# A change to a kernel

A Trainium2 kernel in raw Bass. Each change is traced through the code before it is run; then its result is given, and at the end why.

## The inputs

From the reference program:

~~~python
D_MODEL = 1024
BATCH = 1
SEQ = 512
DEPTH = 1
DEC_BATCH = 8
DEC_SEQ = 8
PAST_LEN = 4096
PAGE_SIZE = 128
RET_HEADS = 4
RET_DK = 128
RET_DV = 128
GLA_HEADS = 4
GLA_DK = 64
GLA_DV = 128
GLA_GATE_RANK = 16
GLA_GATE_NORM = 16.0
CHUNK = 64
ROPE_BASE = 10000.0
N_EXPERTS = 64
TOP_K = 8
N_GROUPS = 8
TOPK_GROUPS = 4
EXPERT_FF = 256
SHARED_FF = 256
ROUTED_SCALE = 2.5
MOE_BLOCK = 128
EPS = 1e-6
RET_QK_W = RET_HEADS * RET_DK
RET_V_W = RET_HEADS * RET_DV
GLA_QK_W = GLA_HEADS * GLA_DK
GLA_V_W = GLA_HEADS * GLA_DV
MIX_W = RET_V_W + GLA_V_W
IN_WIDTHS = (RET_QK_W, RET_QK_W, RET_V_W, RET_V_W,
             GLA_QK_W, GLA_QK_W, GLA_V_W, GLA_V_W, GLA_GATE_RANK)
IN_W = sum(IN_WIDTHS)
IN_SPLITS = tuple(int(s) for s in np.cumsum(IN_WIDTHS)[:-1])
kernel_name = "hybrid_retention_gla_moe_step"
_drawn_inputs = setup_inputs
def setup_inputs(seed: int = 0) -> dict:
    key = jax.random.key(seed)
    ks = jax.random.split(key, 32)
    f32 = jnp.float32
    def nrm(k, shape, scale):
        return jax.random.normal(k, shape, f32) * scale
    L = DEPTH
    D = D_MODEL
    return {
        "x_prompt": nrm(ks[0], (BATCH, SEQ, D), 1.0),
        "x_sample": nrm(ks[1], (DEC_BATCH, DEC_SEQ, D), 1.0),
        "state_ret": nrm(ks[2], (L, DEC_BATCH, RET_HEADS, RET_DK, RET_DV), 0.5),
        "state_gla": nrm(ks[3], (L, DEC_BATCH, GLA_HEADS, GLA_DK, GLA_DV), 1.0),
        "c_prompt": nrm(ks[4], (BATCH, D), 1.0),
        "c_sample": nrm(ks[5], (DEC_BATCH, D), 1.0),
        "w_ada": nrm(ks[6], (L, D, 6 * D), 0.2 * D ** -0.5),
        "b_ada": nrm(ks[7], (L, 6 * D), 0.02),
        "norm_pre_mix": 1.0 + nrm(ks[8], (L, D), 0.05),
        "norm_post_mix": 1.0 + nrm(ks[9], (L, D), 0.05),
        "norm_pre_ffn": 1.0 + nrm(ks[10], (L, D), 0.05),
        "norm_post_ffn": 1.0 + nrm(ks[11], (L, D), 0.05),
        "w_in": nrm(ks[12], (L, D, IN_W), D ** -0.5),
        "gla_gate_up": nrm(ks[13], (L, GLA_GATE_RANK, GLA_QK_W), GLA_GATE_RANK ** -0.5),
        "gla_gate_bias": nrm(ks[14], (L, GLA_QK_W), 0.1),
        "ret_norm_w": 1.0 + nrm(ks[15], (L, RET_HEADS, RET_DV), 0.05),
        "ret_norm_b": nrm(ks[16], (L, RET_HEADS, RET_DV), 0.02),
        "gla_norm_w": 1.0 + nrm(ks[17], (L, GLA_HEADS, GLA_DV), 0.05),
        "w_out": nrm(ks[18], (L, MIX_W, D), MIX_W ** -0.5),
        "w_router": nrm(ks[19], (L, D, N_EXPERTS), D ** -0.5),
        "router_bias": nrm(ks[20], (L, N_EXPERTS), 0.01),
        "w_exp_gate": nrm(ks[21], (L, N_EXPERTS, D, EXPERT_FF), D ** -0.5),
        "w_exp_up": nrm(ks[22], (L, N_EXPERTS, D, EXPERT_FF), D ** -0.5),
        "w_exp_down": nrm(ks[23], (L, N_EXPERTS, EXPERT_FF, D), EXPERT_FF ** -0.5),
        "w_sh_gate": nrm(ks[24], (L, D, SHARED_FF), D ** -0.5),
        "w_sh_up": nrm(ks[25], (L, D, SHARED_FF), D ** -0.5),
        "w_sh_down": nrm(ks[26], (L, SHARED_FF, D), SHARED_FF ** -0.5),
    }
def setup_inputs(seed=0):
    import zlib
    import numpy as np
    out = dict(_drawn_inputs(seed))
    spreads = {}
    factors = {'norm_post_mix': 6.328,
     'norm_pre_ffn': 2.808,
     'norm_post_ffn': 8.0,
     'ret_norm_w': 6.888,
     'ret_norm_b': 8.0,
     'gla_norm_w': 5.802}
    for name, (base, spread) in spreads.items():
        noise = np.random.default_rng([zlib.crc32(name.encode()), seed]).standard_normal(out[name].shape)
        drawn = base * np.exp(spread * noise) if base else spread * noise
        out[name] = jnp.asarray(drawn.astype(out[name].dtype))
    for name, factor in factors.items():
        out[name] = (out[name] * factor).astype(out[name].dtype)
    return out
~~~

## The kernel

This version passes the check below. Parts that the changes do not touch are left out, as marked.

~~~python
import concourse.bass as bass
from concourse import mybir
from concourse.alu_op_type import AluOpType as ALU
from contextlib import ExitStack
import numpy as np
F32 = mybir.dt.float32
F32R = mybir.dt.float32r
BF16 = mybir.dt.bfloat16
I32 = mybir.dt.int32
U32 = mybir.dt.uint32
ACT = mybir.ActivationFunctionType
AX = mybir.AxisListType
P = 128
D = 1024
KT = D // P
SEQ, SB, SS = 512, 8, 8
NS = SB * SS
N = SEQ + NS
PT = SEQ // P
NT = PT + 1
ROWS = [P] * PT + [NS]
# ... lines 22 to 32 left out
IN_W = C_GA + RANK
C_GO = C_GQ
E, G, TOPK, TOPG, FF = 64, 8, 8, 4, 256
FK = FF // P
# ... lines 37 to 39 left out
NCOND = 1 + SB
GAMMA = [1.0 - 2.0 ** (-5.0 - h) for h in range(H)]
EMPTY = 8192.0
FAR = 1.0e6
# ... lines 44 to 50 stand in the diff
AHEAD = 5
GATHER_AHEAD = 4
SPLIT = 6
PART = SPLIT // 2
INFO = 6
# ... lines 56 to 73 left out
WORK0 = PROJ0 + NT * IN_W
# ... lines 75 to 77 left out
RING_AT = [WORK0, ST0]
GU_AT = [WORK0, ST0, PROJ0, PROJ0 + NT * D]
W_COLS = (2 * KT * FF, FK * D)
# ... lines 81 to 110 left out
    half = DK // 2
# ... lines 112 to 136 left out
def hybrid_step(nc, x_prompt, x_sample, state_ret, state_gla, c_prompt, c_sample, w_ada, b_ada, norm_pre_mix,
# ... lines 138 to 141 left out
    with ctx:
        def sb(name, shape, dt=F32):
            return ctx.enter_context(nc.sbuf_tensor(name, shape, dt))
        def sem(name):
            return ctx.enter_context(nc.semaphore(name))
        def over_arena(name, at, shape, dt=F32R):
# ... lines 148 to 161 left out
        w_gu = [over_arena(f"w_gu{n}", at, [P, 2, KT, FF], F32) for n, at in enumerate(GU_AT)]
        POS0 = PROJ0 + 10 * D
        pos_tab = over_arena("pos_tab", POS0, [P, MAXC * ECOL * NT], BF16)
        OH0 = POS0 + MAXC * ECOL * NT // 2
        onehot = over_arena("onehot", OH0, [P, 2, NT, T], BF16)
        XT0 = OH0 + NT * T
# ... lines 168 to 171 left out
        def region(at, *dims, rows=P, start=0):
            n = int(np.prod(dims))
            v = arena[start:start + rows, at:at + n]
            if len(dims) == 2:
                return v.rearrange("p (a b) -> p a b", a=dims[0])
            if len(dims) == 3:
                return v.rearrange("p (a b c) -> p a b c", a=dims[0], b=dims[1])
            if len(dims) == 4:
                return v.rearrange("p (a b c d) -> p a b c d", a=dims[0], b=dims[1], c=dims[2])
            return v
        def K(name, rows=P):
            o, n = _consts[name]
            return arena[0:rows, o:o + n]
        ident = K("ident")
        proj = region(PROJ0, NT, IN_W)
        hT = region(HT0, KT, N)
# ... lines 188 to 219 left out
        PR_OFF = [0, 512, 896, 1152]
# ... lines 221 to 241 left out
        shared = region(PROJ0 + 5 * D, NT, D)
        x_raw = region(XT0 + 4 * SPLIT * T, 2, 2, T)
        HB0 = XT0 + 4 * SPLIT * T + 4 * T
        h2_buf = region(HB0, 2, D)
        w_sh = region(MOD0, KT, 2 * FF)
        w_sh_down_buf = region(MOD0 + KT * 2 * FF, FK, D)
        assert HB0 + 2 * D <= WORK0
        w_router_buf = sb("w_router_buf", [P, KT, E])
        r_bias = sb("r_bias", [P, E])
        small_at = [_consts["dret"][0]]
        def small(*dims, rows=P):
            at = small_at[0]
# ... lines 254 to 256 left out
        scores, sel, sel2, zeros = small(NT, E), small(E), small(E), small(E)
# ... lines 258 to 260 left out
        taken, taken_far = small(NT, E), small(NT, E)
        weight = region(_consts["dret_s"][0] + 1008, NT, E)
        weight_left = region(_consts["dret_s"][0] + 1008 + NT * E, NT, E)
        assert 1008 + 2 * NT * E <= _consts["seq_rows"][0] - _consts["dret_s"][0]
        wsum = small(4)
        blocks_e = small(4, rows=E)
        in_reach = small(P, rows=E)
        rowf = small(5, P, rows=1)
        tab = region(_consts["before"][0] + P, 4, P, rows=1).bitcast(I32)
        act_rows = region(MOD0 + 2 * FK * D + 4 * FK * T, 2, FF)
        silu_g = region(MOD0 + 2 * FK * D + 4 * FK * T + 2 * FF, 2, FF)
        w_dn = [region(a + W_COLS[0], FK, D) for a in RING_AT]
        x_rows = region(HB0, 2, D)
# ... lines 274 to 281 stand in the diff
        row_idx = sb("row_idx", [P, U], I32)
        slot_w = sb("slot_w", [P, U])
        ranks_low = [region(GU_AT[t % 3 if t < 3 else t - 3], 4, D) for t in range(NT)]
        ranks_mid = [region(a, 2, D) for a in (ST0 + D, WORK0 + D, WORK0 + W_COLS[0] + W_COLS[1], HT0, WORK0 + W_COLS[0])]
        ranks_high = [region(a, 2, D) for a in (ST0 + W_COLS[0], MOD0, MOD0 + 2 * D, _consts["dret"][0], HB0)]
        ffn_sum = [region(a, D) for a in (HB0 + 2 * D, POS0, _consts["dret_s"][0], WORK0, ST0)]
        assert HB0 + 3 * D <= WORK0 and POS0 + D <= XT0
        sq2 = region(WORK0 + 8 * D, D)
        bcg2 = [region(WORK0 + 9 * D, D), region(HT0 + 3 * D, D)]
        ps = ctx.enter_context(nc.psum_tensor("ps", [P, 8, 512], F32))
        s_const = sem("consts_in")
        s_cond = sem("cond_in")
        s_rows = sem("rows_in")
# ... lines 295 to 368 left out
        s_mt = sem("mix_transposed")
        s_mte = sem("mixT_ready")
        s_wout = sem("w_out_in")
        s_wo = sem("mix_psum")
        s_q1 = sem("mix_square_sum")
        s_r1 = sem("mix_rstd")
        s_x1 = sem("x1_ready")
# ... lines 376 to 378 left out
        s_h2d = [sem("h2_stored0"), sem("h2_stored1")]
        s_h2t = sem("h2_transposed")
        s_h2T = sem("h2T_ready")
        s_lg = sem("logits")
        s_sig = sem("router_scores")
        s_tk = sem("experts_taken")
        s_pos = sem("positions_block_ends_and_table_psum")
        s_blk = sem("block_counts_and_blocks_in_reach")
        s_tab = sem("table_ready")
        s_sgu = sem("shared_gate_up")
        s_ssi = sem("shared_silu")
        s_sm = sem("shared_act")
        s_sht = sem("shared_actT_psum")
        s_shte = sem("shared_actT")
        s_sy = sem("shared_psum")
        s_sye = sem("shared_ready")
        s_wgu = [sem(f"w_gate_up_in{b}") for b in range(U)]
        s_wdn = [sem(f"w_down_in{r}") for r in range(RING)]
# ... lines 397 to 423 left out
        s_yb = [sem(f"rank_rows_in{t}") for t in range(NT)]
        s_add = sem("combined")
        s_q3 = sem("ffn_square_sum")
        s_r3 = sem("ffn_rstd")
# ... lines 428 to 434 stand in the diff
            return a_prompt[0, t * P:(t + 1) * P, :] if t < PT else a_sample.rearrange("b s d -> (b s) d")
        def last_turn(eng):
            return eng.value_load(tab[0:1, 3, 0:1], min_val=-(-MIN_BLOCKS // U) - 1, max_val=-(-MAX_BLOCKS // U) - 1)
        @block.sync
        def _(sp):
# ... lines 440 to 451 left out
            sp.dma_start(mod1_bias.rearrange("p c n -> p (c n)"), b_ada[0:1, 0:2 * D]).then_inc(s_rows, 16)
            sp.dma_start(norm_mix, norm_pre_mix[0:1, :].broadcast_to([P, D])).then_inc(s_rows, 16)
# ... lines 454 to 465 left out
            sp.dma_start(gate_bias[:, :], gla_gate_bias[0:1, :].broadcast_to([P, GK_W])).then_inc(s_small, 16)
            sp.dma_start(w_router_buf[:, :, :], w_router[0].rearrange("(p k) e -> p k e", k=KT)).then_inc(s_small, 16)
            sp.dma_start(r_bias[:, :], router_bias[0:1, :].broadcast_to([P, E])).then_inc(s_small, 16)
# ... lines 469 to 476 left out
            sp.dma_start(mod2_bias.rearrange("p c n -> p (c n)"), b_ada[0:1, 2 * D:6 * D]).then_inc(s_rows, 16)
            for at, w in ((0, norm_post_mix), (2, norm_pre_ffn), (3, norm_post_ffn)):
                sp.dma_start(mod2[:, 2 * at:2 * at + 2].rearrange("p c n -> p (c n)"),
                             w[0:1, :].broadcast_to([NCOND, D])).then_inc(s_rows, 16)
# ... lines 481 to 493 left out
            for n, w in enumerate((ret_norm_w, ret_norm_b, gla_norm_w)):
                sp.dma_start(head_w[:, n], w.rearrange("a h v -> a (h v)").broadcast_to([P, RET_W])).then_inc(s_small, 16)
# ... lines 496 to 511 left out
            sp.dma_start(bc2[:, 0:3].rearrange("p c d -> p (c d)"), mod_rows[0:1, 0:3 * D].broadcast_to([P, 3 * D])).then_inc(s_bc2, 16)
            def load_x_again(t):
                if t >= 2:
                    sp.wait_ge(s_x1, t - 1)
                sp.dma_start(x_buf[0:ROWS[t], t % 2], tok_rows(x_prompt, x_sample, t)).then_inc(s_x[t % 2], 16)
            def store_h2(t):
                sp.wait_ge(s_h2, t + 1)
                sp.dma_start(h2_rows[t * P:t * P + ROWS[t], :], h2_buf[0:ROWS[t], t % 2]).then_inc(s_h2d[t % 2], 16)
            load_x_again(0)
            load_x_again(1)
            for n, w in enumerate((w_sh_gate, w_sh_up)):
                sp.dma_start(w_sh[:, :, n * FF:(n + 1) * FF],
                             w[0].rearrange("(p k) f -> p k f", k=KT)).then_inc(s_rows, 16)
            sp.dma_start(w_sh_down_buf, w_sh_down[0].rearrange("(p k) d -> p k d", k=FK)).then_inc(s_rows, 16)
# ... lines 526 to 535 left out
            for b in range(SB):
                sp.dma_start(bc2[b * SS:(b + 1) * SS, 3:6].rearrange("p c d -> p (c d)"),
                             mod_rows[1 + b:2 + b, 0:3 * D].broadcast_to([SS, 3 * D])).then_inc(s_bc2, 16)
# ... lines 539 to 543 left out
            def load_gate_up(j, b, wait):
                e = sp.value_load(tab[0:1, 2, bass.ds(j, 1)] if not isinstance(j, int) else tab[0:1, 2, j:j + 1],
                                  min_val=0, max_val=E - 1)
                if wait:
                    sp.wait_ge(s_gu, j - U + 1)
                gate = w_exp_gate[0, bass.ds(e, 1)].rearrange("a (p k) f -> (a p) k f", k=KT)
                up = w_exp_up[0, bass.ds(e, 1)].rearrange("a (p k) f -> (a p) k f", k=KT)
                sp.dma_start(w_gu[b][:, 0], gate).then_inc(s_wgu[b], 16)
                sp.dma_start(w_gu[b][:, 1], up).then_inc(s_wgu[b], 16)
            def load_down(j, b, wait):
                e = sp.value_load(tab[0:1, 2, bass.ds(j, 1)] if not isinstance(j, int) else tab[0:1, 2, j:j + 1],
                                  min_val=0, max_val=E - 1)
                if wait:
                    sp.wait_ge(s_dlo, j - RING + 1)
                down = w_exp_down[0, bass.ds(e, 1)].rearrange("a (p k) d -> (a p) k d", k=FK)
# ... lines 559 to 569 stand in the diff
            for rows, buf in kept(N, shared):
                sp.dma_start(rows, buf).then_inc(s_mst, 16)
            sp.wait_ge(s_mst, 32 + 64)
            load_gate_up(3, 3, False)
            sp.dma_start(bcg2[0], mod_rows[0:1, 3 * D:4 * D].broadcast_to([P, D])).then_inc(s_bcg, 16)
            for b in range(SB):
                sp.dma_start(bcg2[1][b * SS:(b + 1) * SS], mod_rows[1 + b:2 + b, 3 * D:4 * D].broadcast_to([SS, D])).then_inc(s_bcg, 16)
# ... lines 577 to 619 left out
            def step(ins):
                steps[0] += 1
                ins.then_inc(s_g, 1)
                g.wait_ge(s_g, steps[0])
# ... lines 624 to 688 left out
        def _(a):
            steps = [0]
            def step(ins):
                steps[0] += 1
                ins.then_inc(s_a, 1)
                a.wait_ge(s_a, steps[0])
# ... lines 695 to 745 left out
            for t in range(NT):
                R = ROWS[t]
                for half in range(2):
                    a.wait_ge(s_rtr, 2 * t + half + 1)
                    a.activation(qkT[:, 4 * half:4 * half + 4, t * P:t * P + R],
                                 ps[:, (2 * t + half) % 4].rearrange("p (k r) -> p k r", k=4)[:, :, 0:R],
                                 ACT.Copy).then_inc(s_qkT, 1)
            for h in range(H):
                a.wait_ge(s_ro, h + 1)
                a.activation(proj[:, 0:PT, C_RQ + h * DV:C_RQ + (h + 1) * DV],
                             ps[:, 6 + h % 2].rearrange("p (t v) -> p t v", t=PT), ACT.Copy).then_inc(s_roe, 1)
                a.wait_ge(s_rso, h + 1)
                a.activation(proj[0:NS, PT, C_RQ + h * DV:C_RQ + (h + 1) * DV], ps[0:NS, 2, 0:DV],
                             ACT.Copy).then_inc(s_rsoe, 1)
            a.wait_ge(s_rst, 1)
            a.activation(ret_out, ps[:, 0].rearrange("p (h v) -> p h v", h=H), ACT.Copy).then_inc(s_rste, 1)
# ... lines 762 to 781 left out
            for t in range(NT):
                R = ROWS[t]
                for n in range(2):
# ... lines 785 to 787 left out
                    a.activation(glT[:, :, n, 0:R], ps[:, 3 + n].rearrange("p (k r) -> p k r", k=4)[:, 0:3, 0:R],
                                 ACT.Copy).then_inc(s_gte, 1)
# ... lines 790 to 802 left out
                a.activation(proj[0:R, t, C_GG:C_GG + RET_W], proj[0:R, t, C_GG:C_GG + RET_W], ACT.Silu).then_inc(s_ng, 1)
            for t in range(NT):
                R = ROWS[t]
                for half in range(2):
                    a.wait_ge(s_mt, 2 * t + half + 1)
                    a.activation(hT[:, 4 * half:4 * half + 4, t * P:t * P + R],
                                 ps[:, 4 + half].rearrange("p (k r) -> p k r", k=4)[:, :, 0:R],
                                 ACT.Copy).then_inc(s_mte, 1)
            def mix_squares(t):
                R = ROWS[t]
                a.wait_ge(s_wo, t + 1)
# ... lines 814 to 817 left out
            def x1_squares(t):
                R = ROWS[t]
                a.wait_ge(s_q1, t + 1)
                a.wait_ge(s_x1, t + 1)
                a.activation(sq_junk2[0:R], x1[0:R, t], ACT.Square, accum_out=ss[0:R, 2, t:t + 1]).then_inc(s_q2, 1)
            def h2T_part(t):
                R = ROWS[t]
                for half in range(2):
                    a.wait_ge(s_h2t, 2 * t + half + 1)
# ... lines 827 to 867 stand in the diff
            def x_high(j, b):
                a.wait_ge(s_xt, j + 1)
                a.activation(xT_hi[:, b % 2], ps[:, 4:6, 0:PART * T], ACT.Copy).then_inc(s_xth, 1)
                a.activation(x_raw[:, b % 2], ps[:, 4:6, PART * T:(PART + 1) * T], ACT.Copy).then_inc(s_xtr, 1)
            def gate_up_high(j, b, part, turns):
                a.wait_ge(s_wgu[b % U], 32 * turns)
                if not (isinstance(j, int) and j < RING):
                    a.wait_ge(s_gu, j - RING + 1)
                ks = slice(part * PART, (part + 1) * PART)
                a.activation(gu_hi[b % RING][:, :, ks], w_gu[b % U][:, :, ks], ACT.Copy).then_inc(s_ghi, 1)
            def down_high(j, b, turns):
                a.wait_ge(s_wdn[b % RING], 16 * (turns * 2 + (b % U // RING - 1)))
# ... lines 880 to 891 stand in the diff
            down_high(0, 0, 1)
            gate_up_high(2, 2, 0, 1)
            def turn(i, is_last):
# ... lines 895 to 919 left out
        def _(v):
            steps = [0]
            def step(ins):
                steps[0] += 1
                ins.then_inc(s_v, 1)
                v.wait_ge(s_v, steps[0])
            def mark(ins, s, k):
                ins.then_inc(s, 1)
                v.wait_ge(s, k)
            def hT_low_part(t):
                R = ROWS[t]
                for half in range(2):
                    v.wait_ge(s_hT, 2 * t + half + 1)
                    at = (slice(None), slice(4 * half, 4 * half + 4), slice(t * P, t * P + R))
                    v.tensor_tensor(hT_lo[at], ps[:, 5 + (2 * t + half) % 3].rearrange("p (k r) -> p k r", k=4)[:, :, 0:R],
                                    hT_hi[at].bitcast(F32), ALU.subtract).then_inc(s_hTl, 1)
            def low_part(g, b):
                v.wait_ge(s_whi, g + 1)
                v.tensor_tensor(w_lo[b][:, :, :], w_in_buf, w_hi[b][:, :, :].bitcast(F32), ALU.subtract).then_inc(s_wlo, 1)
# ... lines 939 to 954 left out
            v.wait_ge(s_rows, 32)
# ... lines 956 to 1151 left out
            def residual(t):
# ... lines 1153 to 1161 left out
                mark(v.tensor_tensor(x1[0:R, t], x1[0:R, t], x_buf[0:R, t % 2], ALU.add), s_x1, t + 1)
                v.wait_ge(s_r2, t + 1)
                if t >= 2:
                    v.wait_ge(s_h2t, 2 * (t - 1))
                    v.wait_ge(s_h2d[t % 2], 16 * (t // 2))
                tmp = bc2_tmp[0:R]
                step(v.scalar_tensor_tensor(out=tmp, in0=x1[0:R, t], scalar=rstd[0:R, 2, t:t + 1], in1=bc2[0:R, o + 2],
                                            op0=ALU.mult, op1=ALU.mult))
# ... lines 1170 to 1181 stand in the diff
                for n in range(G):
                    step(v.max(out=top8[0:R, n], in_=se[:, n * 8:(n + 1) * 8]))
                step(v.tensor_tensor(gsc[0:R, TOPG:], top8[0:R, :, 0], top8[0:R, :, 1], ALU.add))
                step(v.max(out=m8[0:R], in_=gsc[0:R]))
                step(v.match_replace(out=gsc2[0:R], in_to_replace=m8[0:R], in_values=gsc[0:R], imm_value=-1.0e30))
                step(v.tensor_tensor(gsc2[0:R, TOPG:], gsc2[0:R, TOPG:], gsc[0:R, TOPG:], ALU.not_equal))
                gm = gsc2[0:R, TOPG:].unsqueeze(2).broadcast_to([R, G, E // G])
                se3 = se.rearrange("p (g n) -> p g n", g=G)
                step(v.tensor_tensor(se3, se3, gm, ALU.mult))
                step(v.tensor_scalar(gsc2[0:R, TOPG:], gsc2[0:R, TOPG:], 1.0e30, -1.0e30, ALU.mult, ALU.add))
                step(v.tensor_tensor(se3, se3, gm, ALU.add))
                step(v.max(out=m8[0:R], in_=se))
                step(v.match_replace(out=sel2[0:R], in_to_replace=m8[0:R], in_values=se, imm_value=-3.0e38))
                tk = taken[0:R, t]
                step(v.tensor_tensor(tk, sel2[0:R], se, ALU.not_equal))
                step(v.tensor_tensor(sel2[0:R], sc, tk, ALU.mult))
                step(v.tensor_reduce(wsum[0:R, 0:1], sel2[0:R], AX.X, ALU.add))
                step(v.reciprocal(wsum[0:R, 1:2], wsum[0:R, 0:1]))
                step(v.tensor_scalar(weight[0:R, t], sel2[0:R], wsum[0:R, 1:2], SCALE, ALU.mult, ALU.mult))
                step(v.tensor_tensor_scan(sel2[0:R], tk, zeros[0:R], 0.0, ALU.add, ALU.add))
                mark(v.tensor_scalar(inf[0:R, 0:E, t, 2], sel2[0:R], -1.0, None, ALU.add), s_tk, t + 1)
            for t in range(NT):
                for i in ((0, 1), (2, 3), (4, 5), (6, 7), ())[t]:
# ... lines 1205 to 1254 stand in the diff
                e = v.value_load(tab[0:1, 1, bass.ds(j, 1)] if not isinstance(j, int) else tab[0:1, 1, j:j + 1],
                                 min_val=0, max_val=E * NT * INFO)
                v.tensor_copy(info[:, b % 2], info_tab[:, bass.ds(e, NT * INFO)]).then_inc(s_oh, 1)
                v.tensor_tensor(onehot[:, b % 2], K("slot_of").unsqueeze(1).broadcast_to([P, NT, T]),
                                pos_tab[:, bass.ds(col, NT)].unsqueeze(2).broadcast_to([P, NT, T]),
                                ALU.is_equal).then_inc(s_oh, 1)
            def slot_info(j, b):
                v.wait_ge(s_info, j + 1)
                at = INFO * j if isinstance(j, int) else j * INFO
                v.tensor_copy(slot_info_kept[0:T, bass.ds(at, INFO)], ps[0:T, 7, 0:INFO]).then_inc(s_kept, 1)
                v.wait_ge(s_kept, j + 1)
                v.scalar_tensor_tensor(out=token_idx[0:T, b:b + 1], in0=slot_info_kept[0:T, bass.ds(at, 1)], scalar=EMPTY,
                                       in1=ps[0:T, 7, 1:2], op0=ALU.add, op1=ALU.add).then_inc(s_idx, 1)
            def row_and_weight(j, b):
                v.wait_ge(s_idx, j + 1)
                at = INFO * j if isinstance(j, int) else j * INFO
                v.tensor_reduce(slot_w[0:T, b:b + 1], slot_info_kept[0:T, bass.ds(at + 3, 3)], AX.X, ALU.add).then_inc(s_wt, 1)
                v.scalar_tensor_tensor(out=row_idx[0:T, b:b + 1], in0=slot_info_kept[0:T, bass.ds(at + 2, 1)], scalar=float(N),
                                       in1=token_idx[0:T, b:b + 1], op0=ALU.mult, op1=ALU.add).then_inc(s_wt, 1)
            def act(j, b):
                v.wait_ge(s_si, j + 1)
                v.tensor_tensor(act_rows[0:T, b % 2].rearrange("q (k p) -> q k p", k=FK),
                                silu_g[0:T, b % 2].rearrange("q (p k) -> q k p", k=FK),
                                ps[0:T, b % 2, FF:2 * FF].rearrange("q (p k) -> q k p", k=FK), ALU.mult).then_inc(s_act, 1)
            def act_T(j, b):
# ... lines 1280 to 1283 left out
                v.tensor_tensor(actT_lo[:, b % 2], raw, actT_hi[:, b % 2].bitcast(F32), ALU.subtract).then_inc(s_ate, 1)
            def down_low(j, b):
                v.wait_ge(s_dhi, j + 1)
                v.tensor_tensor(down_lo[:, :, :], w_dn[b % RING], down_hi[:, :, :].bitcast(F32), ALU.subtract).then_inc(s_dlo, 1)
            def gate_up_low(j, b, part):
                v.wait_ge(s_ghi, j * 2 + (part + 1))
                ks = slice(part * PART, (part + 1) * PART)
                v.tensor_tensor(gu_lo[b % U][:, :, ks], w_gu[b % U][:, :, ks], gu_hi[b % RING][:, :, ks].bitcast(F32),
                                ALU.subtract).then_inc(s_glo, 1)
            def x_low(j, b):
# ... lines 1294 to 1309 stand in the diff
            act_T(0, 0)
            slots(U, U)
            x_low(1, 1)
            down_low(0, 0)
            slot_info(U, 0)
            gate_up_low(2, 2, 0)
# ... lines 1316 to 1371 left out
        def _(pe):
# ... lines 1373 to 1383 left out
            pe.wait_ge(s_rows, 32)
# ... lines 1385 to 1471 left out
            for h in range(H):
# ... lines 1473 to 1489 left out
                for I in range(PT):
                    for J in range(I + 1):
                        at = PR_OFF[J] + (I - J) * P
# ... lines 1493 to 1618 left out
            def out_half(t, half):
                if half == 0:
# ... lines 1621 to 1623 left out
                    if t >= 2:
                        pe.wait_ge(s_x1, t - 1)
                for k in range(KT):
                    o = pe.matmul(ps[0:ROWS[t], 2 * (t % 2) + half], hT[:, k, t * P:t * P + ROWS[t]],
                                  w_out_buf[:, k, half * 512:half * 512 + 512], start=(k == 0), stop=(k == KT - 1))
                if half:
                    o.then_inc(s_wo, 1)
# ... lines 1631 to 1651 stand in the diff
            out_half(0, 0)
            out_half(0, 1)
            state_mm(0)
# ... lines 1655 to 1664 left out
            pe.wait_ge(s_mte, 2 * NT)
            state_mm(5)
            pe.wait_ge(s_gkve, 5)
# ... lines 1668 to 1732 stand in the diff
                    pe.wait_ge(s_idx, j)
                    pe.wait_ge(s_kept, j)
                for t in range(NT):
                    o = pe.matmul(ps[0:T, 7, 0:INFO], onehot[:, b % 2, t], info[:, b % 2, t * INFO:(t + 1) * INFO],
                                  start=(t == 0), stop=(t == NT - 1))
                o.then_inc(s_info, 1)
            def x_transposed(i, b):
                pe.wait_ge(s_xg[b % 2], 16 * (i * (U // 2) + (b // 2 + 1)))
                for k in range(KT):
                    bank, at = (k // PART, k % PART) if k < SPLIT else (k - SPLIT, PART)
                    o = pe.transpose(ps[:, 4 + bank, at * T:(at + 1) * T], x_rows[0:T, b % 2, k * P:(k + 1) * P],
                                     ident[0:T, 0:T])
                o.then_inc(s_xt, 1)
# ... lines 1746 to 1766 left out
            def down_mm(j, b):
# ... lines 1768 to 1770 left out
                for half in range(2):
                    for k in range(FK):
                        for n, (x, w) in enumerate(((actT_hi, down_hi), (actT_hi, down_lo), (actT_lo, down_hi))):
# ... lines 1774 to 1783 stand in the diff
            slot_info(U, U)
            def turn(i, is_last):
                for b in range(U):
                    if not is_last or b + 1 < U:
                        gate_up_mm(i * U + (b + 1), b + 1)
                    if not is_last or b + 2 < U:
                        x_transposed(i, b + 2)
# ... lines 1791 to 1825 left out
~~~

## The check

Each version is built for the chip and then run in the instruction-level simulator with its race detector on. The run must end, and the outputs must be finite and agree with the reference within bounds. A version can fail by a data race, a semaphore race, a deadlock, NaN or inf, wrong values, a read of memory that it has not written, or a refusal by the build. The simulator fills memory that was never written with NaN and refuses most reads of bytes that still belong to an earlier tile.

## Change 1, to the kernel above

~~~diff
--- before.py
+++ after.py
@@ -44,7 +44,7 @@
 T = 112
 MAXC = -(-N // T)
 MAX_BLOCKS = E + N * TOPK // T
-MIN_BLOCKS = -(-N * TOPK // T)
+MIN_BLOCKS = E
 ECOL = E + 1
 U = 4
 RING = 2
@@ -274,8 +274,10 @@
         y_rows = region(_consts["dret"][0], 2, D)
         sh_act = region(XT0, NT, FF)
         sh_silu = region(XT0 + NT * FF, 2, FF)
-        sh_actT = region(XT0 + (NT + 2) * FF, NT, FK, P)
-        assert (2 * NT + 2) * FF <= HB0 - XT0
+        sh_actT = [region(at, FK, P) for at in [HB0 + 2 * D + t * FF for t in range(PT)] + [XT0 + SPLIT // 2 * T]]
+        assert HB0 + 2 * D + PT * FF <= WORK0 and (NT + 2) * FF <= HB0 - XT0
+        chunk_at = sb("chunk_at", [P, MAXC])
+        chunks_used = sb("chunks_used", [E, MAXC])
         info = sb("info", [P, 2, NT * INFO], BF16)
         slot_info_kept = sb("slot_info_kept", [P, INFO * (MAX_BLOCKS + U)])
         token_idx = sb("token_idx", [P, U], I32)
@@ -428,7 +430,9 @@
         s_fin = sem("out_ready")
         s_out = sem("outputs_stored")
         GS_BANK, GO_BANK = (5, 0), (7, 1)
-        SY_BANK = (0, 6)
+        SY_BANK = (0, 2)
+        SGU_BANK = (5, 3)
+        RT_BANK, SHT_BANK = 4, 6
         GKV_BANK = (6, 6, 6, 6, 6, 5, 5, 5)
         block = ctx.enter_context(nc.Block())
         def tok_rows(a_prompt, a_sample, t):
@@ -559,11 +563,13 @@
                 sp.dma_start(w_dn[b % RING], down).then_inc(s_wdn[b % RING], 16)
             for rows, buf in kept(0, x1):
                 sp.dma_start(rows, buf).then_inc(s_mst, 16)
+            sp.wait_ge(s_wo, NT)
+            for n, w in enumerate((w_exp_gate, w_exp_up)):
+                sp.dma_start(w_gu[0][:, n], w[0, 0:1].rearrange("a (p k) f -> (a p) k f", k=KT)).then_inc(s_wgu[0], 16)
+            sp.dma_start(w_dn[0], w_exp_down[0, 0:1].rearrange("a (p k) d -> (a p) k d", k=FK)).then_inc(s_wdn[0], 16)
             sp.wait_ge(s_tab, 1)
-            sp.wait_ge(s_wo, NT)
-            for j in range(RING):
-                load_gate_up(j, j, False)
-                load_down(j, j, False)
+            load_gate_up(1, 1, False)
+            load_down(1, 1, False)
             sp.wait_ge(s_mst, 32 + 32)
             load_gate_up(2, 2, False)
             sp.wait_ge(s_sye, NT)
@@ -827,41 +833,42 @@
                     a.activation(hT[:, 4 * half:4 * half + 4, t * P:t * P + R],
                                  ps[:, 6 + half].rearrange("p (k r) -> p k r", k=4)[:, :, 0:R],
                                  ACT.Copy).then_inc(s_h2T, 1)
+            def router_sigmoid(t):
+                R = ROWS[t]
+                a.wait_ge(s_lg, t + 1)
+                a.activation(scores[0:R, t], ps[0:R, RT_BANK, t * E:(t + 1) * E], ACT.Sigmoid).then_inc(s_sig, 1)
             def shared_silu(t):
                 R = ROWS[t]
-                a.wait_ge(s_lg, t + 1)
-                a.activation(scores[0:R, t], ps[0:R, 6, 0:E], ACT.Sigmoid).then_inc(s_sig, 1)
                 a.wait_ge(s_sgu, t + 1)
                 if t >= 2:
                     a.wait_ge(s_sm, t - 1)
-                a.activation(sh_silu[0:R, t % 2], ps[0:R, 4 + t % 2, 0:FF], ACT.Silu).then_inc(s_ssi, 1)
+                a.activation(sh_silu[0:R, t % 2], ps[0:R, SGU_BANK[t % 2], 0:FF], ACT.Silu).then_inc(s_ssi, 1)
+            def shared_T(t):
+                R = ROWS[t]
+                a.wait_ge(s_sht, t + 1)
+                at = t % 2 * FF
+                a.activation(sh_actT[t][:, :, 0:R], ps[:, SHT_BANK, at:at + FK * P].rearrange("p (k r) -> p k r", k=FK)[:, :, 0:R],
+                             ACT.Copy).then_inc(s_shte, 1)
+            def shared_out(t):
+                R = ROWS[t]
+                a.wait_ge(s_sy, t + 1)
+                a.activation(shared[0:R, t].rearrange("p (c n) -> p c n", c=2), ps[0:R, SY_BANK[t % 2]:SY_BANK[t % 2] + 2],
+                             ACT.Copy).then_inc(s_sye, 1)
             for t in range(NT):
                 mix_squares(t)
                 if t >= 2:
                     h2T_part(t - 2)
                 x1_squares(t)
-                if t >= 3:
-                    shared_silu(t - 3)
+                if t in (2, 3):
+                    router_sigmoid(t - 2)
+            router_sigmoid(2)
+            h2T_part(3)
+            shared_silu(0)
+            router_sigmoid(3)
+            h2T_part(4)
+            router_sigmoid(4)
+            shared_silu(1)
             shared_silu(2)
-            h2T_part(3)
-            shared_silu(3)
-            h2T_part(4)
-            shared_silu(4)
-            def shared_T(t):
-                R = ROWS[t]
-                a.wait_ge(s_sht, t + 1)
-                a.activation(sh_actT[:, t, :, 0:R], ps[:, 2 + t % 2, 0:FK * P].rearrange("p (k r) -> p k r", k=FK)[:, :, 0:R],
-                             ACT.Copy).then_inc(s_shte, 1)
-            def shared_out(t):
-                R = ROWS[t]
-                a.wait_ge(s_sy, t + 1)
-                a.activation(shared[0:R, t].rearrange("p (c n) -> p c n", c=2), ps[0:R, SY_BANK[t % 2]:SY_BANK[t % 2] + 2],
-                             ACT.Copy).then_inc(s_sye, 1)
-            shared_T(0)
-            for t in range(1, NT):
-                shared_T(t)
-                shared_out(t - 1)
-            shared_out(NT - 1)
             def silu(j, b):
                 a.wait_ge(s_gu, j + 1)
                 a.activation(silu_g[0:T, b % 2], ps[0:T, b % 2, 0:FF], ACT.Silu).then_inc(s_si, 1)
@@ -880,12 +887,22 @@
                 if not (isinstance(j, int) and j < 1):
                     a.wait_ge(s_y, j)
                 a.activation(down_hi[:, :, :], w_dn[b % RING], ACT.Copy).then_inc(s_dhi, 1)
-            a.wait_ge(s_tab, 1)
-            a.wait_ge(s_sye, NT)
             gate_up_high(0, 0, 0, 1)
+            shared_T(0)
+            shared_T(1)
+            shared_out(0)
             gate_up_high(0, 0, 1, 1)
+            shared_out(1)
+            shared_T(2)
+            shared_out(2)
+            shared_silu(3)
+            shared_silu(4)
+            shared_T(3)
+            shared_T(4)
+            gate_up_high(1, 1, 0, 1)
+            shared_out(3)
             x_high(0, 0)
-            gate_up_high(1, 1, 0, 1)
+            shared_out(4)
             silu(0, 0)
             gate_up_high(1, 1, 1, 1)
             x_high(1, 1)
@@ -1170,12 +1187,14 @@
                 mark(v.tensor_tensor(h2_buf[0:R, t % 2].rearrange("q (k p) -> q k p", k=KT),
                                      tmp.rearrange("q (p k) -> q k p", k=KT),
                                      bc2[0:R, o + 1].rearrange("q (p k) -> q k p", k=KT), ALU.add), s_h2, t + 1)
-            def route(t):
+            def shared_act(t):
                 R = ROWS[t]
                 v.wait_ge(s_ssi, t + 1)
                 mark(v.tensor_tensor(sh_act[0:R, t].rearrange("q (k p) -> q k p", k=FK),
                                      sh_silu[0:R, t % 2].rearrange("q (p k) -> q k p", k=FK),
-                                     ps[0:R, 4 + t % 2, FF:2 * FF].rearrange("q (p k) -> q k p", k=FK), ALU.mult), s_sm, t + 1)
+                                     ps[0:R, SGU_BANK[t % 2], FF:2 * FF].rearrange("q (p k) -> q k p", k=FK), ALU.mult), s_sm, t + 1)
+            def route(t):
+                R = ROWS[t]
                 v.wait_ge(s_sig, t + 1)
                 sc, se = scores[0:R, t], sel[0:R]
                 step(v.tensor_tensor(se, sc, r_bias[0:R], ALU.add))
@@ -1205,50 +1224,55 @@
                     state_step(i)
                     if i + 1 < 2 * H:
                         v_of_state(i + 1)
+                if t == 1:
+                    v.wait_ge(s_mt, 2 * NT)
+                    step(v.memset(pos_tab[:, :], -FAR))
+                    for c in range(MAXC):
+                        step(v.memset(chunk_at[:, c:c + 1], -float(c * T)))
                 residual(t)
-                if t >= 3:
-                    route(t - 3)
-            for t in range(2, NT):
-                route(t)
+                if t in (2, 3):
+                    route(t - 2)
+            route(2)
+            shared_act(0)
+            route(3)
+            shared_act(1)
+            route(4)
+            shared_act(2)
             piece = [inf[:, 0:E, :, 3 + c].rearrange("p e t -> p t e") for c in range(3)]
+            step(v.tensor_scalar(taken_far[:, :, :], taken[:, :, :], FAR, -FAR, ALU.mult, ALU.add))
             step(v.tensor_copy(piece[0], weight[:, :, :]))
             step(v.tensor_tensor(weight_left[:, :, :], weight[:, :, :], piece[0], ALU.subtract))
+            v.wait_ge(s_pos, 1)
+            cnt, nb = blocks_e[:, 0:1], blocks_e[:, 1:2]
+            step(v.tensor_copy(cnt, ps[0:E, RT_BANK, NT * E:NT * E + 1]))
+            step(v.tensor_scalar(chunks_used[:, 1:], chunk_at[0:E, 1:], cnt, 0.0, ALU.add, ALU.is_gt))
+            step(v.tensor_reduce(nb, chunks_used[:, 1:], AX.X, ALU.add))
+            mark(v.tensor_scalar(nb, nb, 1.0, None, ALU.add), s_blk, 1)
+            step(v.tensor_tensor(taken_far[:, :, :], taken_far[:, :, :],
+                                 ps[:, RT_BANK, 0:NT * E].rearrange("p (t e) -> p t e", t=NT), ALU.add))
+            pt = pos_tab[:, :].rearrange("p (c e t) -> p c e t", c=MAXC, e=ECOL)
             step(v.tensor_copy(piece[1], weight_left[:, :, :]))
-            step(v.tensor_tensor(piece[2], weight_left[:, :, :], piece[1], ALU.subtract))
-            pt = pos_tab[:, :].rearrange("p (c e t) -> p c e t", c=MAXC, e=ECOL)
-            step(v.memset(pos_tab[:, :], -FAR))
-            step(v.tensor_scalar(taken_far[:, :, :], taken[:, :, :], FAR, -FAR, ALU.mult, ALU.add))
-            v.wait_ge(s_pos, 1)
-            step(v.tensor_tensor(taken_far[:, :, :], taken_far[:, :, :],
-                                 ps[:, 4, 0:NT * E].rearrange("p (t e) -> p t e", t=NT), ALU.add))
-            for c in range(MAXC):
-                step(v.tensor_scalar(pt[:, c, 0:E, :].rearrange("p e t -> p t e"), taken_far[:, :, :], -float(c * T), None, ALU.add))
-            cnt, nb = blocks_e[:, 0:1], blocks_e[:, 1:2]
-            step(v.tensor_copy(cnt, ps[0:E, 5, 0:1]))
-            step(v.tensor_scalar(nb, cnt, 0.0, None, ALU.is_gt))
-            for c in range(1, MAXC):
-                o = v.scalar_tensor_tensor(out=nb, in0=cnt, scalar=float(c * T), in1=nb, op0=ALU.is_gt, op1=ALU.add)
-                if c < MAXC - 1:
-                    step(o)
-                else:
-                    mark(o, s_blk, 1)
             v.wait_ge(s_pos, 2)
-            step(v.tensor_copy(blocks_e[:, 2:3], ps[0:E, 5, 8:9]))
+            step(v.tensor_copy(blocks_e[:, 2:3], ps[0:E, RT_BANK, NT * E + 8:NT * E + 9]))
             mark(v.tensor_scalar(in_reach[:, :], K("count", E), blocks_e[:, 2:3], None, ALU.is_ge), s_blk, 2)
+            for t in range(NT):
+                step(v.tensor_tensor(pt[:, :, 0:E, t], taken_far[:, t].unsqueeze(1).broadcast_to([P, MAXC, E]),
+                                     chunk_at[:, :].unsqueeze(2).broadcast_to([P, MAXC, E]), ALU.add))
             v.wait_ge(s_pos, 3)
             e_row, c_row, n_row = rowf[:, 0], rowf[:, 1], rowf[:, 2]
-            step(v.tensor_copy(e_row, ps[0:1, 3, 0:P]))
-            step(v.tensor_tensor(c_row, K("count", 1), ps[0:1, 3, P:2 * P], ALU.subtract))
+            step(v.tensor_copy(e_row, ps[0:1, 7, 0:P]))
+            step(v.tensor_tensor(c_row, K("count", 1), ps[0:1, 7, P:2 * P], ALU.subtract))
             step(v.tensor_scalar(c_row, c_row, float(MAXC - 1), None, ALU.min))
             step(v.scalar_tensor_tensor(out=c_row, in0=c_row, scalar=float(ECOL), in1=e_row, op0=ALU.mult, op1=ALU.add))
             step(v.tensor_scalar(tab[:, 0], c_row, float(NT), None, ALU.mult))
             step(v.tensor_scalar(tab[:, 1], e_row, float(NT * INFO), None, ALU.mult))
             step(v.tensor_scalar(tab[:, 2], e_row, float(E - 1), None, ALU.min))
-            step(v.tensor_copy(rowf[:, 3, 0:1], ps[0:1, 3, 2 * P:2 * P + 1]))
+            step(v.tensor_copy(rowf[:, 3, 0:1], ps[0:1, 7, 2 * P:2 * P + 1]))
             step(v.tensor_scalar(n_row, K("count", 1), float(U), rowf[:, 3, 0:1], ALU.mult, ALU.is_lt))
             step(v.tensor_reduce(rowf[:, 4, 0:1], n_row, AX.X, ALU.add))
             step(v.tensor_scalar(rowf[:, 4, 0:1], rowf[:, 4, 0:1], -1.0, None, ALU.add))
             mark(v.tensor_copy(tab[:, 3, 0:1], rowf[:, 4, 0:1]), s_tab, 1)
+            step(v.tensor_tensor(piece[2], weight_left[:, :, :], piece[1], ALU.subtract))
             def slots(j, b):
                 col = v.value_load(tab[0:1, 0, bass.ds(j, 1)] if not isinstance(j, int) else tab[0:1, 0, j:j + 1],
                                    min_val=0, max_val=(MAXC * ECOL - 1) * NT)
@@ -1294,16 +1318,20 @@
                 v.wait_ge(s_xth, j + 1)
                 v.wait_ge(s_xtr, j + 1)
                 v.tensor_tensor(xT_lo[:, b % 2], ps[:, 4:6, 0:PART * T], xT_hi[:, b % 2].bitcast(F32), ALU.subtract).then_inc(s_xtl, 1)
-            v.wait_ge(s_sye, NT)
-            v.wait_ge(s_h2d[0], 48)
-            v.wait_ge(s_h2d[1], 32)
-            for j in range(U):
-                slots(j, j)
-                slot_info(j, j)
+            slots(0, 0)
+            gate_up_low(0, 0, 0)
+            slot_info(0, 0)
+            shared_act(3)
+            slots(1, 1)
+            gate_up_low(0, 0, 1)
+            slot_info(1, 1)
+            shared_act(4)
+            slots(2, 2)
+            slot_info(2, 2)
             row_and_weight(0, 0)
-            gate_up_low(0, 0, 0)
-            gate_up_low(0, 0, 1)
             x_low(0, 0)
+            slots(3, 3)
+            slot_info(3, 3)
             gate_up_low(1, 1, 0)
             act(0, 0)
             gate_up_low(1, 1, 1)
@@ -1631,21 +1659,39 @@
             def h2_transposed(t):
                 pe.wait_ge(s_h2, t + 1)
                 transpose_rows(lambda k: h2_buf[0:ROWS[t], t % 2, k * P:(k + 1) * P], t, 6, s_h2t, s_h2T, 2)
-            def router_and_shared(t):
+            def router(t):
                 R = ROWS[t]
                 pe.wait_ge(s_h2T, 2 * t + 2)
-                if t < NT - 2:
-                    pe.wait_ge(s_h2T, 2 * t + 4 if t < 2 else 2 * t + 2)
-                if t:
-                    pe.wait_ge(s_sig, t)
                 for k in range(KT):
-                    o = pe.matmul(ps[0:R, 6, 0:E], hT[:, k, t * P:t * P + R], w_router_buf[:, k, :], start=(k == 0), stop=(k == KT - 1))
+                    o = pe.matmul(ps[0:R, RT_BANK, t * E:(t + 1) * E], hT[:, k, t * P:t * P + R], w_router_buf[:, k, :],
+                                  start=(k == 0), stop=(k == KT - 1))
                 o.then_inc(s_lg, 1)
+            def shared_gate_up(t):
+                R = ROWS[t]
                 if t >= 2:
                     pe.wait_ge(s_sm, t - 1)
                 for k in range(KT):
-                    o = pe.matmul(ps[0:R, 4 + t % 2], hT[:, k, t * P:t * P + R], w_sh[:, k], start=(k == 0), stop=(k == KT - 1))
+                    o = pe.matmul(ps[0:R, SGU_BANK[t % 2]], hT[:, k, t * P:t * P + R], w_sh[:, k], start=(k == 0), stop=(k == KT - 1))
                 o.then_inc(s_sgu, 1)
+            def shared_transposed(t):
+                R = ROWS[t]
+                pe.wait_ge(s_sm, t + 1)
+                if t >= 2:
+                    pe.wait_ge(s_shte, t - 1)
+                for k in range(FK):
+                    at = t % 2 * FF + k * P
+                    o = pe.transpose(ps[:, SHT_BANK, at:at + R], sh_act[0:R, t, k * P:(k + 1) * P], ident[0:R, 0:R])
+                o.then_inc(s_sht, 1)
+            def shared_down(t):
+                R = ROWS[t]
+                pe.wait_ge(s_shte, t + 1)
+                if t >= 2:
+                    pe.wait_ge(s_sye, t - 1)
+                for half in range(2):
+                    for k in range(FK):
+                        o = pe.matmul(ps[0:R, SY_BANK[t % 2] + half], sh_actT[t][:, k, 0:R],
+                                      w_sh_down_buf[:, k, half * 512:half * 512 + 512], start=(k == 0), stop=(k == FK - 1))
+                o.then_inc(s_sy, 1)
             for t in range(3):
                 mixed_transposed(t)
             pe.wait_ge(s_wout, 16)
@@ -1668,65 +1714,50 @@
             h2_transposed(0)
             out_half(3, 0)
             state_mm(6)
+            router(0)
             out_half(3, 1)
             h2_transposed(1)
             state_mm(7)
-            pe.wait_ge(s_rows, 16 * 9)
-            router_and_shared(0)
             out_half(4, 0)
+            router(1)
             out_half(4, 1)
             pe.wait_ge(s_gkve, 2 * H)
-            pe.wait_ge(s_sig, 1)
             h2_transposed(2)
-            router_and_shared(1)
-            router_and_shared(2)
-            pe.wait_ge(s_sig, 3)
+            pe.wait_ge(s_rows, 16 * 9)
+            shared_gate_up(0)
+            router(2)
             h2_transposed(3)
-            router_and_shared(3)
-            pe.wait_ge(s_sig, 4)
+            pe.wait_ge(s_h2T, 8)
+            router(3)
             h2_transposed(4)
-            router_and_shared(4)
-            def shared_transposed(t):
-                R = ROWS[t]
-                pe.wait_ge(s_sm, t + 1)
-                if t >= 2:
-                    pe.wait_ge(s_shte, t - 1)
-                for k in range(FK):
-                    o = pe.transpose(ps[:, 2 + t % 2, k * P:k * P + R], sh_act[0:R, t, k * P:(k + 1) * P], ident[0:R, 0:R])
-                o.then_inc(s_sht, 1)
-            def shared_down(t):
-                R = ROWS[t]
-                pe.wait_ge(s_shte, t + 1)
-                if t >= 2:
-                    pe.wait_ge(s_sye, t - 1)
-                for half in range(2):
-                    for k in range(FK):
-                        o = pe.matmul(ps[0:R, SY_BANK[t % 2] + half], sh_actT[:, t, k, 0:R],
-                                      w_sh_down_buf[:, k, half * 512:half * 512 + 512], start=(k == 0), stop=(k == FK - 1))
-                o.then_inc(s_sy, 1)
+            pe.wait_ge(s_x1, PT)
+            shared_gate_up(1)
+            router(4)
+            shared_gate_up(2)
+            shared_transposed(0)
+            shared_transposed(1)
+            pe.wait_ge(s_x1, NT)
+            shared_down(0)
             pe.wait_ge(s_sig, NT)
-            shared_transposed(0)
-            for t in range(1, NT):
-                shared_transposed(t)
-                if t < NT - 1:
-                    shared_down(t - 1)
             pe.wait_ge(s_tk, NT)
             for t in range(NT):
                 for u in range(t):
-                    pe.matmul(ps[:, 4, t * E:(t + 1) * E], K("ones"), taken[:, u], start=(u == 0), stop=False)
-                pe.matmul(ps[:, 4, t * E:(t + 1) * E], K("before"), taken[:, t], start=(t == 0), stop=True)
-            for t in range(NT):
-                o = pe.matmul(ps[0:E, 5, 0:1], taken[:, t], K("ones")[:, 0:1], start=(t == 0), stop=(t == NT - 1))
+                    pe.matmul(ps[:, RT_BANK, t * E:(t + 1) * E], K("ones"), taken[:, u], start=(u == 0), stop=False)
+                pe.matmul(ps[:, RT_BANK, t * E:(t + 1) * E], K("before"), taken[:, t], start=(t == 0), stop=True)
+            for t in range(NT):
+                o = pe.matmul(ps[0:E, RT_BANK, NT * E:NT * E + 1], taken[:, t], K("ones")[:, 0:1], start=(t == 0), stop=(t == NT - 1))
             o.then_inc(s_pos, 1)
-            shared_down(NT - 2)
+            shared_down(1)
             pe.wait_ge(s_blk, 1)
-            pe.matmul(ps[0:E, 5, 8:9], K("upto", E), blocks_e[:, 1:2], start=True, stop=True).then_inc(s_pos, 1)
-            pe.wait_ge(s_shte, NT)
+            pe.matmul(ps[0:E, RT_BANK, NT * E + 8:NT * E + 9], K("upto", E), blocks_e[:, 1:2], start=True, stop=True).then_inc(s_pos, 1)
+            shared_transposed(2)
+            shared_down(2)
             pe.wait_ge(s_blk, 2)
-            pe.matmul(ps[0:1, 3, 0:P], K("ones", E)[:, 0:1], in_reach, start=True, stop=True)
-            pe.matmul(ps[0:1, 3, P:2 * P], blocks_e[:, 1:2], in_reach, start=True, stop=True)
-            pe.matmul(ps[0:1, 3, 2 * P:2 * P + 1], blocks_e[:, 1:2], K("ones", E)[:, 0:1], start=True, stop=True).then_inc(s_pos, 1)
-            shared_down(NT - 1)
+            pe.matmul(ps[0:1, 7, 0:P], K("ones", E)[:, 0:1], in_reach, start=True, stop=True)
+            pe.matmul(ps[0:1, 7, P:2 * P], blocks_e[:, 1:2], in_reach, start=True, stop=True)
+            pe.matmul(ps[0:1, 7, 2 * P:2 * P + 1], blocks_e[:, 1:2], K("ones", E)[:, 0:1], start=True, stop=True).then_inc(s_pos, 1)
+            pe.wait_ge(s_sye, 2)
+            shared_gate_up(3)
             def slot_info(j, b):
                 pe.wait_ge(s_oh, j * 2 + 2)
                 if not (isinstance(j, int) and j < 1):
@@ -1774,10 +1805,18 @@
                             o = pe.matmul(ps[0:T, 2 + half], x[:, b % 2, k], w[:, k, half * 512:half * 512 + 512],
                                           start=(k == 0 and n == 0), stop=(k == FK - 1 and n == 2))
                 o.then_inc(s_y, 1)
+            slot_info(0, 0)
+            shared_gate_up(4)
+            slot_info(1, 1)
+            shared_transposed(3)
+            shared_transposed(4)
+            shared_down(3)
+            slot_info(2, 2)
+            pe.wait_ge(s_sm, NT)
+            x_transposed(0, 0)
+            shared_down(4)
+            slot_info(3, 3)
             pe.wait_ge(s_sye, NT)
-            for j in range(U):
-                slot_info(j, j)
-            x_transposed(0, 0)
             gate_up_mm(0, 0)
             act_transposed(0, 0)
             x_transposed(0, 1)
~~~

### Trace

1. The hunks in order.
   - `MIN_BLOCKS` becomes E.
   - `sh_actT` becomes five separate regions, and `chunk_at` and `chunks_used` are new SBUF.
   - `SY_BANK` is (0,2), `SGU_BANK` (5,3), `RT_BANK` 4, `SHT_BANK` 6.
   - SP preloads expert 0 before `s_tab`.
   - ACT splits the sigmoid from the silu, and interleaves `shared_T` and `shared_out` with `gate_up_high` and `x_high`.
   - V splits off `shared_act`, and moves the position table and the block counts.
   - V's first turn loses `s_sye` and `s_h2d` waits and is interleaved with `shared_act(3)` and `shared_act(4)`.
   - PE splits router, gate/up, transpose and down, and moves tiles 3 and 4 among the first `slot_info` calls.

2. Does expert 0 always own block 0? `nb` is the count of chunks c≥1 with cnt − 112c > 0, plus 1.0. Every expert gets at least one block, so block 0 is expert 0, and at least E = 64 blocks exist. MAX_BLOCKS is 64 + 4608//112 = 64 + 41 = 105, and `nb` summed over the experts stays at or below it. The preload matches `tab[0:1, 2]` at j=0. SP increments `s_wgu[0]` twice by 16, as `gate_up_high(0, 0, 0, 1)` expects with 32. It closes.

3. Can router tiles collide in bank 4 with the sigmoid reads? `router(1)` waits `s_h2T` ≥ 4, so on `h2T_part(1)`. ACT issues `router_sigmoid(0)` in trip t=2, before `h2T_part(1)` in trip 3. ScalarE is strict FIFO by the Trainium skill's page on TensorE. `router(2)` needs 6, so `h2T_part(2)` in trip 4, after `router_sigmoid(1)` in trip 3. `router(3)` needs 8: `h2T_part(3)` follows `router_sigmoid(2)`. `router(4)` needs 10: `h2T_part(4)` follows `router_sigmoid(3)`. All five are ordered, and the position matmuls wait `s_sig` NT and `s_tk` NT.

4. Is bank 4 free when the `upto` matmul writes it? PE runs it after `pe.wait_ge(s_blk, 1)`. V increments `s_blk` with `nb`, and only then reads `ps[:, RT_BANK, 0:NT * E]` (columns 0 to 319) into `taken_far`. The matmul writes column 328 on partitions 0 to 63. Nothing orders the two. The bytes are disjoint, but the Trainium skill's PSUM page says two engines on one bank and quadrant collide whatever the columns. This is an open bank conflict, certain to be unordered; whether the checker tests banks or bytes is not printed.

5. Bank 6 has the same form. `shared_transposed(0)` fills columns 0:256 and `shared_transposed(1)` columns 256:512, with only `s_sm` ≥ 2 before the second. ACT's `shared_T(0)` may read the first half at that time. Bytes are disjoint, the bank is shared. The reuse by t=2 waits `s_shte` ≥ 1, and t=3 ≥ 2, so bytes are safe.

6. Banks 0 to 3 and 5. `shared_down(1)` writes banks 2 and 3; gate/up tile 1 sat in bank 3, and `shared_transposed(1)` already waited `s_sm` ≥ 2. `shared_gate_up(3)` rewrites bank 3 after `s_sye` ≥ 2. `shared_down(3)` waits `s_sye` ≥ 2, and `shared_transposed(3)` waited `s_sm` ≥ 4. `x_transposed(0, 0)` writes banks 4 and 5 after `s_sm` NT = 5, so `shared_act(4)` has left bank 5. No byte overlaps here.

7. Could the new interleaving deadlock? PE reaches `shared_gate_up(3)` after `shared_down(2)`, needing `shared_T(2)`, which ACT issues after `shared_out(1)`, and that follows `shared_down(1)`, already issued. ACT's `shared_silu(3)` follows. V's `slot_info(0, 0)` needs PE `slot_info(0, 0)`, next on PE after `shared_gate_up(3)`. Then `shared_act(3)` needs `s_ssi` 4, available. `shared_gate_up(4)` follows PE `slot_info(0, 0)`; `shared_act(4)` follows V `slot_info(1, 1)`. `shared_transposed(3)` and `(4)` find `s_sm` 4 and 5. No cycle appears.

8. Where do the `sh_actT` tiles live? Tiles 0 to 3 sit at HB0 + 2D + t·256, asserted below WORK0. Tile 4 sits at XT0 + SPLIT//2·T = XT0 + 336, with FK·P = 256 columns: 336 to 591. `sh_act` occupies XT0 to XT0+1279, so tile 4 overlaps `sh_act[1]` (256–511) and `sh_act[2]` (512–767). PE reads those in `shared_transposed(1)` and `(2)`, before `shared_transposed(4)` releases `shared_T(4)`. That overlap closes.

9. Does it also overlap the expert x buffers? `x_raw` starts at XT0 + 4·SPLIT·T = XT0 + 2688, which leaves four buffers of SPLIT·T = 672 words: `xT_hi` and `xT_lo`, two each. The declarations themselves are left out; with `xT_hi` first, `xT_hi[:, 0]` spans XT0 to XT0+671, and tile 4 (336–591) lies wholly within it. `x_high` writes 2·PART·T = 672 words per buffer, so the whole span.

10. Is `x_high(0, 0)` held until PE is done with tile 4? PE's order is `x_transposed(0, 0)`, then `shared_down(4)`, whose operand is `sh_actT[t][:, k, 0:R]` with t=4. ACT's order is `x_high(0, 0)`, then `shared_out(4)`. `x_high` waits only `a.wait_ge(s_xt, j + 1)`, that is 1, met by `x_transposed(0, 0)`, which PE issues before `shared_down(4)`. ACT's preceding `shared_out(3)` waits `s_sy` ≥ 4, the down of tile 3. No wait names the fifth. So ACT writes columns 0–671 while PE is about to read 336–591.

11. The other sharers of that span show the contrast. `x_high(1, 1)` comes after `silu(0, 0)`, which waits `s_gu` ≥ 1, behind `shared_down(4)` on PE. `x_low(0, 0)` comes after `shared_act(4)` on V, so `sh_silu` at 1280–1791 is finished. Only buffer 0 of `xT_hi` is early.

12. Weighing: the unordered ACT write and PE read of `sh_actT[4]` is met on every schedule as a data race, and if it lands early it would also spoil the sample rows. The bank-sharing in steps 4 and 5 is of the same letter. No deadlock or build refusal shows. The forecast is a data race on SBUF between `x_high(0, 0)` and `shared_down(4)`.

Verdict before the run: it fails with a data race (chance of passing: 6 in 100).

### Result

The version failed with a data race.

~~~text
PsumBankConflict: PSUM bank conflict (core 0): Activation READ(ps) and the earlier PE WRITE(ps) both use PSUM bank 6, partitions 0-31, and nothing orders them: the earlier instruction is PE instruction #2185 and engine Activation is only synchronized with PE instructions through #2183.
Prior Instruction I-5057 :  PE Matmult out=[dt.float32@ps_set+3456:[[4096, 128], [1, 128]]] in=[dt.float32@arena_set:[[51056, 128], [1, 128]], dt.float32@arena_set+23711:[[51056, 128], [1, 128]]] start_tensor_calc=True stop_tensor_calc=True is_transpose=True tile_size=(128, 128) tile_position=(0, 0)  update:S[shared_actT_psum]++1
Current Instruction I-1303 : ACT Activation wait:S[shared_actT_psum]>=1 out=[dt.float32@arena_set+28511:[[51056, 128], [1, 256]]] in=[dt.float32@ps_set+3072:[[4096, 128], [1, 256]], 0, 1, 0] func=ActivationFunctionType.Copy  update:S[shared_actT]++1
~~~

## Why change 1 failed

Another version passed the same check. Against the failing version (the hunks that bear on the fault; 4 others are left out):

~~~diff
--- before.py
+++ after.py
@@ -274,7 +274,7 @@
         y_rows = region(_consts["dret"][0], 2, D)
         sh_act = region(XT0, NT, FF)
         sh_silu = region(XT0 + NT * FF, 2, FF)
-        sh_actT = [region(at, FK, P) for at in [HB0 + 2 * D + t * FF for t in range(PT)] + [XT0 + SPLIT // 2 * T]]
+        sh_actT = [region(HB0 + 2 * D + t * FF, FK, P) for t in range(PT)] + [region(HB0 - 2 * T, FK, NS)]
         assert HB0 + 2 * D + PT * FF <= WORK0 and (NT + 2) * FF <= HB0 - XT0
         chunk_at = sb("chunk_at", [P, MAXC])
         chunks_used = sb("chunks_used", [E, MAXC])
@@ -432,7 +432,8 @@
         GS_BANK, GO_BANK = (5, 0), (7, 1)
         SY_BANK = (0, 2)
         SGU_BANK = (5, 3)
-        RT_BANK, SHT_BANK = 4, 6
+        RT_BANK = (4, 4, 4, 2, 4)
+        SHT_BANK = (6, 7, 6, 6, 5)
         GKV_BANK = (6, 6, 6, 6, 6, 5, 5, 5)
         block = ctx.enter_context(nc.Block())
         def tok_rows(a_prompt, a_sample, t):
@@ -846,8 +847,7 @@
             def shared_T(t):
                 R = ROWS[t]
                 a.wait_ge(s_sht, t + 1)
-                at = t % 2 * FF
-                a.activation(sh_actT[t][:, :, 0:R], ps[:, SHT_BANK, at:at + FK * P].rearrange("p (k r) -> p k r", k=FK)[:, :, 0:R],
+                a.activation(sh_actT[t][:, :, 0:R], ps[:, SHT_BANK[t], 0:FK * P].rearrange("p (k r) -> p k r", k=FK)[:, :, 0:R],
                              ACT.Copy).then_inc(s_shte, 1)
             def shared_out(t):
                 R = ROWS[t]
@@ -1244,16 +1244,16 @@
             step(v.tensor_tensor(weight_left[:, :, :], weight[:, :, :], piece[0], ALU.subtract))
             v.wait_ge(s_pos, 1)
             cnt, nb = blocks_e[:, 0:1], blocks_e[:, 1:2]
-            step(v.tensor_copy(cnt, ps[0:E, RT_BANK, NT * E:NT * E + 1]))
+            step(v.tensor_copy(cnt, ps[0:E, 4, NT * E:NT * E + 1]))
             step(v.tensor_scalar(chunks_used[:, 1:], chunk_at[0:E, 1:], cnt, 0.0, ALU.add, ALU.is_gt))
             step(v.tensor_reduce(nb, chunks_used[:, 1:], AX.X, ALU.add))
             mark(v.tensor_scalar(nb, nb, 1.0, None, ALU.add), s_blk, 1)
             step(v.tensor_tensor(taken_far[:, :, :], taken_far[:, :, :],
-                                 ps[:, RT_BANK, 0:NT * E].rearrange("p (t e) -> p t e", t=NT), ALU.add))
+                                 ps[:, 4, 0:NT * E].rearrange("p (t e) -> p t e", t=NT), ALU.add))
             pt = pos_tab[:, :].rearrange("p (c e t) -> p c e t", c=MAXC, e=ECOL)
             step(v.tensor_copy(piece[1], weight_left[:, :, :]))
             v.wait_ge(s_pos, 2)
-            step(v.tensor_copy(blocks_e[:, 2:3], ps[0:E, RT_BANK, NT * E + 8:NT * E + 9]))
+            step(v.tensor_copy(blocks_e[:, 2:3], ps[0:E, 7, 300:301]))
             mark(v.tensor_scalar(in_reach[:, :], K("count", E), blocks_e[:, 2:3], None, ALU.is_ge), s_blk, 2)
             for t in range(NT):
                 step(v.tensor_tensor(pt[:, :, 0:E, t], taken_far[:, t].unsqueeze(1).broadcast_to([P, MAXC, E]),
@@ -1676,11 +1682,12 @@
             def shared_transposed(t):
                 R = ROWS[t]
                 pe.wait_ge(s_sm, t + 1)
-                if t >= 2:
-                    pe.wait_ge(s_shte, t - 1)
+                if t == 2:
+                    pe.wait_ge(s_shte, 1)
+                elif t == 3:
+                    pe.wait_ge(s_shte, 3)
                 for k in range(FK):
-                    at = t % 2 * FF + k * P
-                    o = pe.transpose(ps[:, SHT_BANK, at:at + R], sh_act[0:R, t, k * P:(k + 1) * P], ident[0:R, 0:R])
+                    o = pe.transpose(ps[:, SHT_BANK[t], k * P:k * P + R], sh_act[0:R, t, k * P:(k + 1) * P], ident[0:R, 0:R])
                 o.then_inc(s_sht, 1)
             def shared_down(t):
                 R = ROWS[t]
@@ -1742,14 +1749,14 @@
             pe.wait_ge(s_tk, NT)
             for t in range(NT):
                 for u in range(t):
-                    pe.matmul(ps[:, RT_BANK, t * E:(t + 1) * E], K("ones"), taken[:, u], start=(u == 0), stop=False)
-                pe.matmul(ps[:, RT_BANK, t * E:(t + 1) * E], K("before"), taken[:, t], start=(t == 0), stop=True)
-            for t in range(NT):
-                o = pe.matmul(ps[0:E, RT_BANK, NT * E:NT * E + 1], taken[:, t], K("ones")[:, 0:1], start=(t == 0), stop=(t == NT - 1))
+                    pe.matmul(ps[:, 4, t * E:(t + 1) * E], K("ones"), taken[:, u], start=(u == 0), stop=False)
+                pe.matmul(ps[:, 4, t * E:(t + 1) * E], K("before"), taken[:, t], start=(t == 0), stop=True)
+            for t in range(NT):
+                o = pe.matmul(ps[0:E, 4, NT * E:NT * E + 1], taken[:, t], K("ones")[:, 0:1], start=(t == 0), stop=(t == NT - 1))
             o.then_inc(s_pos, 1)
             shared_down(1)
             pe.wait_ge(s_blk, 1)
-            pe.matmul(ps[0:E, RT_BANK, NT * E + 8:NT * E + 9], K("upto", E), blocks_e[:, 1:2], start=True, stop=True).then_inc(s_pos, 1)
+            pe.matmul(ps[0:E, 7, 300:301], K("upto", E), blocks_e[:, 1:2], start=True, stop=True).then_inc(s_pos, 1)
             shared_transposed(2)
             shared_down(2)
             pe.wait_ge(s_blk, 2)
~~~

The message names bank 6. Its PE write starts at 3456 = 6·512 + 384, the second transpose (k=1) of `shared_transposed(1)`. Its ACT read starts at 3072, columns 0 to 255 of bank 6, waiting `shared_actT_psum` ≥ 1: that is `shared_T(0)`.

`SHT_BANK` is 6 for every tile, and only the column offset `at = t % 2 * FF` separates the two. PE issues `shared_transposed(0)` and then `shared_transposed(1)`, which waits only `pe.wait_ge(s_sm, t + 1)`; the `s_shte` wait begins at t=2. So nothing keeps PE out of bank 6 while ACT reads tile 0. The message agrees: ACT is synchronized through #2183, and #2185 is beyond it. The passing kernel used banks `2 + t % 2` with the same `s_shte` wait from t=2, so consecutive tiles lay in different banks.

`SHT_BANK = (6, 7, 6, 6, 5)`, with its uses in `shared_T` and `shared_transposed`, removes the pair. The waits `s_shte` ≥ 1 for t=2, unchanged, and ≥ 3 for t=3, which was ≥ 2, guard the reuses of bank 6. This is a cure.

The deciding rule is the message's and the Trainium skill's PSUM page's: two engines may not share a bank and quadrant at once, even at disjoint columns. By that page a chip raises `PSUM_COLLISION` and colliding reads mostly return wrong data, so a chip would be harmed too whenever the two accesses overlap in time.

The trace in hindsight. The outcome was reached by another cause: step 12 named SBUF, "between `x_high(0, 0)` and `shared_down(4)`"; the reported pair is `shared_T(0)` and `shared_transposed(1)` in bank 6. Step 5 had that pair exactly but left it as a doubt.

Step 4 rightly said that "whether the checker tests banks or bytes is not printed"; the message answers it: the checker tests banks.

The result settles step 5. Step 4's conflict in bank 4 is not in the message; the passing version moves that write to `ps[0:E, 7, 300:301]`. Steps 9 to 11 rest on a guessed `xT_hi` layout; no wait orders that pair, and the passing version places tile 4 at `HB0 - 2 * T`. Neither was shown by a run, so step 12's "met on every schedule as a data race" is unsupported. Step 10 also overstates the read: tile 4 has R = 64, so `shared_down(4)` reads only columns 336–399 and 464–527.

To carry over. When a change packs successive tiles of one PE-to-ACT handoff into halves of a single PSUM bank, check that each PE write waits for the earlier tile's ACT read, since disjoint columns do not separate two engines.
